# A change to a kernel

A Trainium2 kernel in raw Bass. Each change is traced through the code before it is run; then its result is given, and at the end why.

## The inputs

From the reference program:

~~~python
D_MODEL = 1024
BATCH = 1
SEQ = 1024
DEPTH = 1
D_MIX = D_MODEL
ATT_HEADS = 8
ATT_KV_HEADS = 2
ATT_HEAD_DIM = D_MIX // 16
ATT_WIDTH = ATT_HEADS * ATT_HEAD_DIM
ATT_KV_WIDTH = ATT_KV_HEADS * ATT_HEAD_DIM
WINDOW = 128
MLSTM_HEADS = 4
MLSTM_WIDTH = D_MIX - ATT_WIDTH
MLSTM_HEAD_DIM = MLSTM_WIDTH // MLSTM_HEADS
MLSTM_CHUNK = 64
QK_CONV_WIDTH = 4
IN_COLS = ATT_WIDTH + 2 * ATT_KV_WIDTH + 4 * MLSTM_WIDTH + 2 * MLSTM_HEADS
X_HEADS = 4
X_HEAD_DIM = D_MODEL // X_HEADS
MEM_LEN = 256
D_FF = 2816
FFN_CONV_WIDTH = 3
RMS_EPS = 1e-6
NEG_BIG = -1e30
CHUNK = 64
HEAD_DIM = 64
D_RWKV = 512
D_ATT = 512
D_MIX_2 = D_RWKV + D_ATT
N_RWKV_HEADS = D_RWKV // HEAD_DIM
N_ATT_HEADS = D_ATT // HEAD_DIM
LORA_W = 64
LORA_A = 64
N_LEFT_CHUNKS = 8
BAND = (N_LEFT_CHUNKS + 1) * CHUNK
REL_CLIP = 128
N_REL = CHUNK + REL_CLIP
GN_EPS = 64e-5
D_SHIFT = 4 * D_RWKV + LORA_W + LORA_A
D_IN = D_SHIFT + 4 * D_ATT
_drawn_inputs = setup_inputs
def setup_inputs(seed=0):
    out = dict(first_inputs(seed))
    for name, value in second_inputs(seed + 1).items():
        if name != "x":
            out[name + "_2"] = value
    return out
def setup_inputs(seed=0):
    import zlib
    import numpy as np
    out = dict(_drawn_inputs(seed))
    spreads = {}
    factors = {'norm_mix_g': 6.933,
     'conv_qk_b': 41.621,
     'attn_sinks': 38.528,
     'norm_xattn_g': 8.0,
     'norm_mem_g': 8.0,
     'norm_ffn_g': 3.826,
     'conv_ffn_b': 5.488,
     'norm_final_g': 2.873,
     'b_ada_2': 4.604,
     'w2_2': 5.276,
     'k_k_2': 200.0,
     'k_a_2': 17.404,
     'lnx_g_2': 12.647,
     'lnx_b_2': 64.0,
     'q_norm_g_2': 22.724,
     'k_norm_g_2': 22.964,
     'rel_bias_2': 30.922}
    for name, (base, spread) in spreads.items():
        noise = np.random.default_rng([zlib.crc32(name.encode()), seed]).standard_normal(out[name].shape)
        drawn = base * np.exp(spread * noise) if base else spread * noise
        out[name] = jnp.asarray(drawn.astype(out[name].dtype))
    for name, factor in factors.items():
        out[name] = (out[name] * factor).astype(out[name].dtype)
    return out
~~~

## The kernel

This version passes the check below. Parts that the changes do not touch are left out, as marked.

~~~python
from contextlib import ExitStack
import concourse.bass as bass
from concourse import mybir
F32 = mybir.dt.float32
F32R = mybir.dt.float32r
TOTAL = 52736
ALU = mybir.AluOpType
ACT = mybir.ActivationFunctionType
AX = mybir.AxisListType
MUL, ADD, SUB, MAX, MIN = ALU.mult, ALU.add, ALU.subtract, ALU.max, ALU.min
EH = 0.6065306597126334
SC = 0.25 * 128.0 ** -0.5
NSLOT = 4
# ... lines 14 to 17 left out
    at = 0
# ... lines 19 to 22 left out
NCOLS = _lay(COLS, [("g_mix", 8), ("g_x", 8), ("g_mem", 8), ("g_ffn", 8), ("g_fin", 8), ("g_n2", 8), ("c", 8),
                    ("b_ada", 24), ("convw", 32), ("convb", 8), ("fw", 66), ("fb", 22), ("mu", 17), ("w0", 4),
                    ("a0", 4), ("kk", 4), ("ka", 4), ("rk", 4), ("qng", 1), ("kng", 1), ("bg", 1), ("gmin", 1), ("gexp", 1)])
NROWS = _lay(ROWS, [("sinks", 8), ("lng", 512), ("lnb", 512)])
NCST = _lay(CST, [("I", 128), ("ones", 128), ("bo", 2), ("mst", 128), ("selh", 512), ("selp", 512)])
NSMALL = 800 + -(NCOLS + NROWS + NCST) % 16
X0 = NCOLS + NROWS + NCST + 32 + NSMALL
PIECES = [X0, 8192, 2048 * NSLOT, 16384, (TOTAL - X0 - 32768) // 16 * 16]
G0 = X0 + 8192
W0 = G0 + NSLOT * 2048
# ... lines 33 to 35 left out
        self.take, self.sems, self.n, self.value, self.marks, self.strict = take, {}, {}, {}, {}, False
# ... lines 37 to 40 left out
    def on(self, name, *event, by=1):
        self.n[name] = self.n.get(name, 0) + by
        assert self.value.setdefault((name, *event), self.n[name]) == self.n[name], (name, event)
        return self.sem(name), by
    def also(self, name, *event):
        assert self.value.setdefault((name, *event), self.n[name]) == self.n[name], (name, event)
    def at(self, name, *event):
        assert not self.strict or (name, *event) in self.value, (name, event)
        return self.sem(name), self.value.get((name, *event), 1)
    def mark(self, engine, name):
        self.marks[engine, name] = {n: v for n, v in self.n.items() if n.endswith("." + engine)}
# ... lines 52 to 69 left out
    def wait_ge(self, sem, value):
        if self.seen.get(id(sem), 0) < value:
            self.seen[id(sem)] = value
            self.eng.wait_ge(sem, value)
# ... lines 74 to 76 left out
        self.free = [[i, [], 0.0] for i in items]
    def take(self):
        return tuple(self.free.pop(0)[0:2])
    def give(self, item, *events):
        self.free.append([item, list(events), 0.0])
        Places.given.append(self.free[-1])
    def soonest(self, n, never):
        return self.free[n - 1][2] if len(self.free) >= n else never
def v3(ap, k):
    return ap.rearrange("p (k n) -> p k n", k=k)
# ... lines 87 to 100 left out
class Memory:
    def __init__(self, nc, ctx, d):
        self.SB, self.SR, self.d = [], [], d
        for i, n in enumerate(PIECES):
            with nc.sbuf_tensor(f"SB{i}", [128, n], F32) as t:
                self.SB.append(t)
            self.SR.append(ctx.enter_context(nc.sbuf_tensor(f"SR{i}", [128, n], F32R)))
# ... lines 108 to 111 left out
        at = 0
# ... lines 113 to 129 left out
    def f32(self, a, n):
        return self.seen(self.SB, a, n)
# ... lines 132 to 135 left out
    def col(self, name, i=0, n=1):
        o = COLS[name][0] + i
        return self.fixed["cols"][:, o:o + n]
# ... lines 139 to 144 left out
    def pair(self, b):
        return self.PS[:, 1024 * b:1024 * b + 1024]
    def bank(self, b):
        return self.PS[:, 512 * b:512 * b + 512]
    def parts(self, a, b, n=512):
        hi, lo = ([self.f32r(o + k * n, n) for k in range(8)] for o in (a, b))
        fhi, flo = ([self.f32(o + k * n, n) for k in range(8)] for o in (a, b))
        return hi, lo, fhi, flo, self.f32(a, 8 * n)
# ... lines 153 to 161 left out
    def first(self):
        work, f32, small = self.work, self.f32, self.small
        self.xh = [[f32(X0 + 4096 * h + 512 * k, 512) for k in range(8)] for h in range(2)]
        self.xs = [[self.XT[:, k, 512 * h:512 * h + 512] for k in range(8)] for h in range(2)]
        self.aqT, self.akT = v3(work(8192, 4096), 4), work(12288, 1024)
        self.avt = v3(work(13312, 1024), 8)
        self.mqk = [work(14336 + 1024 * m, 1024) for m in range(8)]
        self.mva = work(22528, 4128).rearrange("p (t h e) -> p t h e", t=8, h=4)
        self.mo = v3(work(26656, 4096), 4)
        self.pads_m = [work(30752, 516), work(31268, 516)]
        self.tmp = work(31784, 512)
# ... lines 173 to 178 left out
        self.R = [f32(X0 + 1024 * i, 1024)[0:4, :] for i in range(6)]
# ... lines 180 to 183 left out
        self.XA = [self.akT, work(13312, 1024)]
        self.Cb = [v3(work(31784, 516), 4), v3(work(6144, 516), 4)]
        self.hbuf = [work(0, 1024), work(1024, 1024)]
        self.memT = [work(28672 + 256 * k, 256) for k in range(8)]
# ... lines 188 to 193 stand in the diff
        self.HM = self.parts(W0 + 30720, W0 + 28672, 256)
        self.H2 = [self.HB, self.HA]
        self.pads_f = [work(6144, 514), work(6658, 514)]
        place = [W0 + (16384 + 1024 * m if m < 16 else 1024 * (m - 16)) for m in range(22)]
        self.ghi, self.glo, self.gf = ([g(a + o, 512) for a in place]
                                       for g, o in ((self.f32r, 512), (self.f32r, 0), (f32, 0)))
    def second(self):
        work, f32, small = self.work, self.f32, self.small
        part = lambda a, b: [tiles(v3(x, 4)) for x in (work(a, 2048), b)]
# ... lines 203 to 209 left out
        self.av = [f32(G0 + 2048 * u + 1024 * i, 1024) for u in (2, 3) for i in range(2)]
# ... lines 211 to 218 left out
        self.lo, self.hsq = work(31746, 512), work(32258, 512)
# ... lines 220 to 233 left out
        hs = lambda h: slice(512 * h, 512 * h + 512)
# ... lines 235 to 237 left out
class Job:
    def __init__(self, name, w, c0, cn, count, src, ready, step, drain, N=512, K=8, cut=8, rows=128, dst=None,
                 view=None, func=ACT.Copy, scale=1.0, wait=(), half=0, base=0):
        self.name, self.w, self.c0, self.cn, self.count, self.src, self.ready = name, w, c0, cn, count, src, ready
        self.step, self.drain, self.N, self.K, self.cut, self.rows, self.dst = step, drain, N, K, cut, rows, dst
        self.view, self.func, self.scale, self.half, self.base = view or (lambda ps: ps), func, scale, half, base
        self.wait = wait if callable(wait) else lambda t: list(wait)
        self.staged, self.aside = {}, dst == "aside"
        if self.aside:
            self.dst, self.wait = (lambda t: self.staged[t][0]), (lambda t: self.staged[t][1])
class Norm:
    def __init__(self, src, ready, gain, parts, free=(), T=512, bias=None, to=None, extra=()):
        self.src, self.ready, self.gain, self.hi, self.lo, self.sq = src, ready, gain, parts[0], parts[1], parts[2]
        self.to, self.squares = to or parts[3], parts[4]
        self.split, self.free, self.T, self.bias, self.extra = to is None, list(free), T, bias, list(extra)
class Scaling:
    def __init__(self, src, ready, free, col, dst, at, l2=False, late=()):
        self.src, self.ready, self.free, self.col, self.at = src, ready, list(free), col, at
        self.dst, self.l2, self.late = dst, l2, list(late)
def normed(tag):
    return lambda k: [("rms.v", "lo", tag, k)]
def tables(m):
    d, jobs = m.d, {}
    def job(name, *a, **k):
        jobs[name] = Job(name, *a, **k)
    hs = lambda h: slice(512 * h, 512 * h + 512)
    UP = lambda e, name: [("upto", e, name)]
# ... lines 265 to 276 stand in the diff
        job(f"mo{h}", w, 2304, 128, 4, src, ok, "copy", "gemm.a", cut=2, func=ACT.Tanh, scale=0.5,
            dst=lambda t, h=h: m.mo[:, t, hs(h)])
        job(f"out{h}", d["w_out"], 0, 128, 8, m.MX[h], lambda k, h=h: [("mix.v", "lo", h, k)], "add", "gemm.v",
            cut=4 if h else 8, dst=lambda t, h=h: m.xs[h][t], wait=lambda t: [("x", 7)], half=h)
        job(f"q{h}", d["wq"], 0, 128, 8, m.H2[h], normed(f"x{h}"), "copy", "gemm.a",
            dst=lambda t, h=h: m.qx[:, t, hs(h)], wait=UP("pe", "kv0"))
        job(f"o{h}", d["wo"], 0, 128, 8, m.H2[h], lambda k, h=h: [("cross.v", "lo", n) for n in range(4 * h, 4 * h + 4)],
            "add", "gemm.v", dst=lambda t, h=h: m.xs[h][t], half=h,
            wait=lambda t, h=h: [("gemm.v", "ev", f"out{h}", t)])
        job(f"ug{h}", d["w_up"], 0, 128, 22, m.HB, normed(f"ffn{h}"), "conv_f", "gemm.a", half=h,
            dst=lambda t: m.gf[t], wait=UP("pe", "down0" if h else "o1"))
        job(f"uu{h}", d["w_up"], 2816, 128, 22, m.HB, normed(f"ffn{h}"), "up", "gemm.v", half=h)
        job(f"down{h}", d["w_down"], 0, 128, 8, (m.ghi, m.glo), lambda k, h=h: [("ffn.v", "lo", h, k)], "add",
            "gemm.v", K=22, dst=lambda t, h=h: m.xs[h][t], half=h,
            wait=lambda t, h=h: [("gemm.v", "ev", f"o{h}", t)])
        w, src, ok = d["w_in2"], m.H2[h], normed(f"n2{h}")
        job(f"av{h}2", w, 3200, 512, 4, src, ok, "copy", "gemm.a", half=h, dst="aside")
        for j in range(4):
            for name, c0, step, drain in (("bq", 2176, "copy", "gemm.a"), ("bk", 2688, "copy", "gemm.a"),
                                          ("bg", 3712, "swish", "gemm.v")):
                job(f"{name}{h}{j}", w, c0 + 128 * j, 128, 1, src, ok, step, drain, cut=1, half=h, dst="aside")
        for name, c0, count, dst, base in (("lo", 2048, 1, [[m.lo], [m.lo]], 16), ("r", 0, 4, m.rr, 0), ("k", 512, 4, m.kk, 4),
# ... lines 299 to 301 left out
            else:
                job(f"{name}{h}", w, c0, 128, count, src, ok, "shift", "gemm.a", cut=1 if h else 2, half=h, base=base,
                    wait=([("pre.pe", "kn", 3)] if name in "kv" else UP("pe", "gemm0")) if h else UP("pe", "down1"),
                    dst=lambda t, dst=dst, h=h: dst[h][t])
        job(f"fin{h}", d["w_out2"], 0, 128, 8, m.OP2[h], lambda k, h=h: [("fin.v", "lo", h, k)], "out", "gemm.v",
            cut=8 if h else 2, half=h)
    job("kx", d["wkv"], 0, 128, 8, m.HM, normed("mem"), "copy", "gemm.a", N=256, dst=lambda t: m.kx[:, t, :],
        wait=UP("pe", "kv0"))
    for c in range(2):
        job(f"vx{c}", d["wkv"], 1024 + 512 * c, 512, 2, m.HM, normed("mem"), "copy", "gemm.a",
            dst=lambda t, c=c: m.vx[:, t, 512 * c:512 * c + 512], wait=UP("pe", "kv0"))
    col = lambda name: lambda k: m.col(name, k)
# ... lines 314 to 320 stand in the diff
                   [*mldone, ("upto", "a", "parts"), ("upto", "v", "parts")]),
        "x1": Norm(m.xs[1], added("out1"), col("g_x"), m.HA, UP("pe", "kv0")),
        "ffn0": Norm(m.xs[0], added("o0"), col("g_ffn"), m.HB, UP("pe", "o0")),
        "ffn1": Norm(m.xs[1], added("o1"), col("g_ffn"), m.HB, UP("pe", "up0")),
    }
    for h in range(2):
        free = UP("pe", ("up1", "down1")[h])
        norms[f"fin{h}"] = Norm(m.xs[h], added(f"down{h}"), col("g_fin"), m.H2[h], free, to=m.xs[h])
# ... lines 329 to 344 left out
def chain(*streams):
    rest = []
    for g in streams:
        ended = False
        while not ended:
            steps, ended = advance(g)
            if isinstance(steps, float):
                yield steps
                continue
            rest += steps
            if not ended:
                yield rest
                rest = []
    return rest
def staggered(units, depth):
    units, live = list(units), []
# ... lines 361 to 385 left out
def work(step):
# ... lines 387 to 415 left out
    if name[:6] == "gates_":
        return {"gates_f": [("pe", 1.8), ("a", 1.2)], "gates_log": [("a", 4.0), ("v", 0.7)],
                "gates_scan": [("v", 4.6)], "gates_max": [("v", 2.8)], "gates_exp": [("a", 1.1), ("v", 2.4), ("a", 2.1)],
# ... lines 419 to 425 stand in the diff
        "rms_rcp": [("v", 3.4)], "hs_sq": [("a", 0.65)],
        "hs_sum": [("pe", 0.9)], "hs_fin": [("v", 0.2), ("a", 1.5), ("v", 0.2)], "hs_t": [("pe", 0.45), ("v", 0.7)],
        "hs_o": [("pe", 0.86), ("v", 0.75)], "lora_t": [("a", 1.9)], "lora": [("pe", 0.9), ("a", 0.75), ("a", 0.75)],
# ... lines 429 to 438 left out
class Order:
    def __init__(self, m):
        self.m = m
        self.jobs, self.norms, self.heads = tables(m)
# ... lines 443 to 445 left out
        self.busy, self.now, self.done = dict.fromkeys(("pe", "v", "a", "g"), 0.0), 0.0, set()
        self.pairs, self.banks = Places([0, 1]), Places([4, 5, 6, 7])
# ... lines 448 to 450 left out
    def emit(self, *steps):
        self.steps += steps
    def run(self, g):
        ended = False
        while not ended:
            steps, ended = advance(g)
            self.steps += steps
# ... lines 458 to 466 left out
    def flow(self, main, *sides):
        sides = [[self.busy["pe"], i, g, False] for i, g in enumerate(sides)]
        live = sides + ([[0.0, len(sides), main, True]] if main else [])
        while live:
            pe = self.busy["pe"]
            s = min(live, key=lambda s: (max(s[0], pe), s[1]))
            self.now = max(s[0], pe)
            Places.given = []
            try:
                steps = next(s[2])
            except StopIteration as e:
                live.remove(s)
                steps = e.value or []
            if isinstance(steps, float):
                s[0] = steps
                if s[3] or len(live) == 1:
                    self.busy["pe"] = max(pe, min(steps, *[x[0] for x in live if x is not s] or [steps]))
                continue
            end = late = ready = 0.0 if s[3] else self.now
            for step in steps:
                if step[0] == "slab" and not self.slabs[step[1]][5]:
                    self.steps.append(step)
                    continue
                chained = step[0][:3] == "ev_" or step[0] == "hs_sum"
                self.steps.append(step)
                late = max(late, self.placed(step, end if chained else ready))
                if step[0] not in ("pre_x", "pre_add", "pre_i"):
                    end = late
            for x in Places.given:
                x[2] = max([self.busy.get(e[0].split(".")[-1], late) for e in x[1]], default=late)
            if not s[3]:
                s[0] = end + 0.2
    def room(self, *needs):
# ... lines 500 to 504 left out
    def after(self, *names):
        while not self.done.issuperset(names):
            yield self.now + 0.5
    def mark(self, name):
        self.steps.append(("mark", name))
    def slab(self, w, k0, kn, c0, cn, parts=True):
        self.slabs.append((w, k0, kn, c0, cn, parts))
        return len(self.slabs) - 1
# ... lines 513 to 524 left out
    def drained(self, j, t, b, q):
        self.banks.give(b, (j.drain, "ev", j.name, t))
        if j.aside:
            i, free = self.stage.take()
            j.staged[t] = (self.m.staging[i], free, i)
            if j.name[:2] not in ("bq", "bk"):
                event = {"shift": ("shift.a", "silu") if j.name[0] == "g" else ("shift.v", "o")}.get(j.step, (j.drain, "ev"))
                self.store(i, j, t, *event, j.name, t)
        if j.step in ("conv_m", "conv_f", "shift"):
            self.conv += 1
            if j.step == "conv_m":
                self.pending += [("conv_t", j, t), ("conv_o", j, t)]
            return ("ev_" + j.step, j, t, b, q, self.conv - 1)
        return ("ev_" + j.step, j, t, b, q)
    def gemmT(self, name, first=0, count=None):
# ... lines 540 to 577 left out
    def rms(self, tag, room=lambda *needs: ()):
        n = self.norms[tag]
        yield [("rms_sq", tag)]
        yield [("rms_add", tag, 0)]
        yield [("rms_add", tag, 1), ("rms_add", tag, 2)]
        yield from room((self.banks, 1))
        b, free = self.banks.take()
        self.banks.give(b, ("rms.v", "mean", tag))
        yield [("rms_sum", tag, b, free)]
        yield from room((self.pairs, 1))
        b, free = self.pairs.take()
        steps = [("rms_rcp", tag, b, free)]
        for k in range(8):
            steps.append(("rms_out", tag, k, b))
            if k % 2 and k < 7:
                yield steps
                steps = []
        self.pairs.give(b, ("rms.v", "o", tag, 7))
        self.done.add(tag)
        return steps
    def ada(self):
        for i in range(12):
            while self.tile < 5 + 3 * i:
                yield self.now + 0.5
            yield from self.room((self.banks, 2))
            b, free = self.banks.take()
            q = self.slab(self.m.d["w_ada"], 0, 8, 256 * i, 256, False)
            self.banks.give(b, ("ada.v", "row", i))
            yield [("slab", q), ("ada_mm", i, b, free, q)]
            yield from self.room((self.banks, 1))
            b, free = self.banks.take()
            self.banks.give(b, ("ada.v", "mod", i))
            yield [("ada_t", i, b, free)]
        self.done.add("ada")
        yield [("ada_end",)]
# ... lines 613 to 617 left out
        b, free = self.pairs.take()
# ... lines 619 to 628 left out
        b, free = self.pairs.take()
# ... lines 630 to 634 left out
        b, free = self.banks.take()
# ... lines 636 to 639 left out
    def windows(self, units):
        while units:
            yield from self.window(*units.pop(0))
    def attended(self):
        yield from self.after(*[("win", u) for u in range(16)])
        self.done.add("att")
        yield [("mark", "att")]
    def gate_logs(self):
        for h in range(2):
            yield from self.after(f"gate{h}", "ha")
            yield [("gates_log", h)]
    def gates(self):
        yield from self.after("g")
        yield from self.room((self.pairs, 1))
        b, free = self.pairs.take()
        self.pairs.give(b, ("gates.v", "m"))
        yield [("gates_f", b, free)]
        yield [("gates_scan", b)]
        yield [("gates_max",)]
        yield [("gates_exp",)]
        yield from self.room((self.banks, 1))
        b, free = self.banks.take()
        self.banks.give(b, ("gates.v", "mc"))
        yield [("gates_t", b, free)]
        self.done.add("gates")
    def mlstm(self, *heads):
        for h in heads:
# ... lines 667 to 676 left out
            for c in range(8):
                yield from self.room((self.banks, 1 + (c < 7)))
                b, free = self.banks.take()
                b2, free2 = self.banks.take() if c < 7 else (None, None)
                if c < 7:
                    self.banks.give(b2, ("ml.v", "C", h, c))
                yield [("ml_c", h, c, b, free, b2, free2)]
                self.banks.give(b, ("ml.v", "h", h, c))
                yield [("ml_h", h, c, b)]
            yield from self.room((self.pairs, 1))
# ... lines 687 to 692 stand in the diff
            self.P.give(i, ha)
        for i in range(2):
            self.PT.give(i, ha)
        self.done.add("ha")
        yield [("mark", "ha"), ("alibi",)]
        yield from self.after("mix1")
    def flagged(self, name, *steps):
        self.done.add(name)
        yield list(steps)
    def cross(self, n):
        b, free = self.pairs.take()
# ... lines 704 to 707 left out
        b, free = self.pairs.take()
# ... lines 709 to 712 left out
        b, free = self.pairs.take()
# ... lines 714 to 727 left out
    def head_norm(self, tag, places):
# ... lines 729 to 731 left out
        b, bfree = places.take()
# ... lines 733 to 737 left out
        b, free = places.take()
# ... lines 739 to 752 left out
        before = f"qk{h}{j - 1}" if j else "qk03" if h else "kk0"
# ... lines 754 to 779 left out
        banks = [(2 * got[a * (n > 3)][0] + a * (n < 4), got[a * (n > 3)][1]) for a in range(2)]
        p = [self.P.take() for _ in range(2)]
        st = self.stat()
        for i, (b, free) in enumerate(got):
# ... lines 784 to 822 left out
        b, free = places.take()
# ... lines 824 to 889 left out
        b, free = P8.take()
# ... lines 891 to 941 left out
    def opens(self):
# ... lines 943 to 953 left out
        self.done.add("open")
    def split_pairs(self):
        self.eight = Places([])
        for _ in range(2):
            i, free = self.pairs.take()
            for b in range(2):
# ... lines 960 to 976 stand in the diff
        self.mark("parts")
        self.run(T("out0"))
        self.emit(("mem_load",))
        self.together(T("out1"), chain(self.rms("mem"), self.rms("x0")))
        self.mark("kv0")
        self.together(chain(T("kx"), N("vx0"), N("vx1")), self.rms("x1"))
        self.mark("kv")
        self.run(T("q0"))
# ... lines 985 to 1012 left out
        self.pairs, self.P, self.PT = Places([]), Places([]), Places([])
        units = [(j, n) for j in range(4) for n in range(8)]
# ... lines 1015 to 1018 left out
        self.banks = self.eight
        for i, free, _ in self.pairs.free:
# ... lines 1021 to 1028 left out
def tensor_program(pe, w, m, S, o):
    on, at, bank, pair, cs = S.on, S.at, m.bank, m.pair, m.cs
# ... lines 1031 to 1033 left out
    def mm(j, b, free, q, ka, kb):
        _, k0, kn, _, cn, _ = o.slabs[q]
        out = bank(b)[0:j.rows, 0:j.N]
        whi, wlo = m.slot_hi(q % NSLOT, kn, cn), m.slot_lo(q % NSLOT, kn, cn)
        hi, lo = j.src[0:2]
# ... lines 1039 to 1050 left out
    def mmN(j, got, q, ka, kb):
        _, k0, kn, _, cn, _ = o.slabs[q]
        whi, wlo = m.slot_hi(q % NSLOT, kn, cn), m.slot_lo(q % NSLOT, kn, cn)
        w.wait_ge(*at("split.v", q))
        for t, (b, free) in enumerate(got):
# ... lines 1056 to 1060 left out
            for k in range(ka, kb):
                hi, lo = j.src[0][k][:, sl], j.src[1][k][:, sl]
# ... lines 1063 to 1068 left out
    def rms_sum(tag, b, free):
# ... lines 1070 to 1075 left out
    def ada_mm(n, b, free, q):
        view = m.slot_raw(q % NSLOT, 8, 256)
        w.wait_ge(*at(f"slot{q % NSLOT}", q))
        w.wait_ge(*at("ada.a", "c"))
# ... lines 1080 to 1086 left out
    def ada_t(n, b, free):
        ps = half(n % 2)
        w.wait_ge(*at("ada.v", "row", n))
        for e in S.each(free):
            w.wait_ge(*e)
        pe.matmul(bank(b)[ps, 0:4], m.arow, m.I[:, 0:128:32], start=True, stop=True).then_inc(*on("ada.pe", "t", n))
    def win_s(n, jp, b, free, p, pfree, st):
# ... lines 1094 to 1101 stand in the diff
            for a in range(2):
                i = pe.matmul(s[:, 2 * a + jj, 0:W], m.aqT[64 * a:64 * a + 64, 2 * jp + jj, n * 128:(n + 1) * 128],
                              m.akT[64 * a:64 * a + 64, (n + 1) * 128 - W:(n + 1) * 128], start=True, stop=True)
        i.then_inc(*on("win.pe", "s", n, jp))
    def win_t(n, jp, b, free, p, q, qfree):
        nk = 2 if n else 1
        P = v3(m.Pv[p], 4)
# ... lines 1109 to 1134 left out
    def gates_f(b, free):
# ... lines 1136 to 1146 left out
        for q, (src, ready) in enumerate(((c1, ("gates.v", "c1")), (iR, ("gates.a", "ws")), (fR, ("gates.a", "em")))):
# ... lines 1148 to 1278 left out
        for _, free in banks:
# ... lines 1280 to 1324 left out
        half = cp // 4
# ... lines 1326 to 1447 left out
    do = dict(mark=lambda name: S.mark("pe", name), mm=mm, mmN=mmN, rms_sum=rms_sum, ada_mm=ada_mm, ada_t=ada_t, win_s=win_s,
# ... lines 1449 to 1457 left out
def vector_program(v, w, m, S, o):
    on, at, bank, pair, small = S.on, S.at, m.bank, m.pair, m.small
    split = [0]
    def slab(q):
        limit = min(q + 3, o.wall if q < o.wall else len(o.slabs))
        while split[0] < limit:
            p = split[0]
            split[0] += 1
            _, _, kn, _, cn, parts = o.slabs[p]
            if parts:
                a = G0 + 2048 * (p % NSLOT)
# ... lines 1469 to 1474 stand in the diff
        for e in S.each(j.wait(t)):
            w.wait_ge(*e)
        v.tensor_scalar(j.dst(t), bank(b)[0:8, :], m.col("bg")[0:8, :], None, ADD).then_inc(
            *on("gemm.v", "ev", j.name, t))
    def ev_add(j, t, b, q):
        w.wait_ge(*at("gemm.pe", q))
        for e in S.each(j.wait(t)):
            w.wait_ge(*e)
        v.tensor_tensor(j.dst(t), bank(b), j.dst(t), ADD).then_inc(*on("gemm.v", "ev", j.name, t))
    def ev_swish(j, t, b, q):
        w.wait_ge(*at("gemm.a", "tanh", j.name, t))
        v.scalar_tensor_tensor(out=j.dst(t), in0=j.dst(t), scalar=1.0, in1=bank(b), op0=ADD, op1=MUL).then_inc(
            *on("gemm.v", "ev", j.name, t))
    def conv(j, t, c, K, pads, weight, bias, tail):
        pad, out, first = pads[c % 2], j.dst(t), K - 1
        if j.half:
            w.wait_ge(*at("conv.v", "tail", j.name[:-1] + "0", t))
            v.tensor_copy(pad[:, 0:first], tail).then_inc(*on("conv.v", "head", j.name, t))
# ... lines 1493 to 1507 left out
    def ev_conv_m(j, t, b, q, c):
# ... lines 1509 to 1519 left out
        v.tensor_tensor(g, bank(b), g, MUL).then_inc(*on("gemm.v", "ev", j.name, t))
        w.wait_ge(*at("ffn.a", "hi", j.half, t))
        v.tensor_tensor(m.glo[t], g, m.ghi[t].bitcast(F32), SUB).then_inc(*on("ffn.v", "lo", j.half, t))
# ... lines 1523 to 1548 left out
    def rms_add(tag, i):
        n = o.norms[tag]
        part = lambda k, c: n.squares[:, k * n.T:(k + c) * n.T]
        if i < 2:
            w.wait_ge(*at("rms.a", "sq", tag, 4 * i + 3))
            v.tensor_tensor(part(4 * i, 2), part(4 * i, 2), part(4 * i + 2, 2), ADD).then_inc(*on("rms.v", "add", tag, i))
        else:
            w.wait_ge(*at("rms.v", "add", tag, 1))
            v.tensor_tensor(part(0, 2), part(0, 2), part(4, 2), ADD).then_inc(*on("rms.v", "add4", tag))
            w.wait_ge(*at("rms.v", "add4", tag))
            v.tensor_tensor(part(0, 1), part(0, 1), part(1, 1), ADD).then_inc(*on("rms.v", "add", tag, 2))
    def rms_sum(tag, b, free):
        n = o.norms[tag]
        w.wait_ge(*at("rms.pe", "sum", tag))
        v.tensor_scalar(n.sq[0], bank(b)[:, 0:n.T], 1.0 / 1024, 1e-6, MUL, ADD).then_inc(*on("rms.v", "mean", tag))
    def rms_rcp(tag, b, free):
        n = o.norms[tag]
        w.wait_ge(*at("rms.a", "root", tag))
# ... lines 1567 to 1572 stand in the diff
            w.wait_ge(*at("rms.a", "hi", tag, i))
            v.tensor_tensor(n.lo[i], n.to[i], n.hi[i].bitcast(F32), SUB).then_inc(*on("rms.v", "lo", tag, i))
        w.wait_ge(*at("cols", 0))
        w.wait_ge(*at("rms.v", "inv", tag))
        for e in S.each([*n.free, *n.extra]):
            w.wait_ge(*e)
        v.scalar_tensor_tensor(out=n.to[k], in0=n.src[k], scalar=n.gain(k), in1=pair(b)[:, 0:n.T], op0=MUL,
                               op1=MUL).then_inc(*on("rms.v", "o", tag, k))
# ... lines 1581 to 1584 left out
    def ada_mm(n, b, free, q):
        w.wait_ge(*at("gemm.pe", q))
        if n:
            w.wait_ge(*at("ada.pe", "t", n - 1))
        v.tensor_copy(m.arow, bank(b)[:, 0:64]).then_inc(*on("ada.v", "row", n))
    def ada_t(n, b, free):
# ... lines 1591 to 1642 left out
    def gates_scan(b):
        iR, _, bR, mR, c1, wi = m.R
# ... lines 1645 to 1727 left out
        hi, lo = m.MX[h][0:2]
# ... lines 1729 to 1734 left out
        mx, nm, sm, _ = stats(st, 4)
# ... lines 1736 to 1756 left out
        v.tensor_tensor(crossed(1, n), h8(pair(b)), crossed(0, n).bitcast(F32), SUB).then_inc(*on("cross.v", "lo", n))
# ... lines 1758 to 1767 left out
            v.tensor_scalar(st, bank(b)[:, 0:n], 1.0 / 64, 1e-6, MUL, ADD).then_inc(*on("hs.v", "mean", tag))
# ... lines 1769 to 1883 left out
    def pre_kn(cp, got):
        KN = m.per[cp % 2]["KN"]
# ... lines 1886 to 1908 left out
    def pre_turn(cp, l, got):
        w.wait_ge(*at("pre.pe", "turn", cp, l))
        for a in range(2):
            T = heads(m.per[cp % 2]["KN"][:, 0:512], a)
            w.wait_ge(*(at("pre.v", "T", cp, l - 1, a) if l else at("pre.v", "T", cp)))
            v.tensor_tensor(T, h4(bank(got[a][0])[:, 0:256]), T, ADD).then_inc(*on("pre.v", "T", cp, l, a))
# ... lines 1915 to 1960 left out
    def seq_var(cp):
        st = small[:, 672 + 16 * (cp % 2):688 + 16 * (cp % 2)]
        w.wait_ge(*at("seq.a", "sq", cp))
# ... lines 1964 to 1966 left out
    def seq_norm(cp):
        y, st = m.ych[cp % 2], small[:, 672 + 16 * (cp % 2):688 + 16 * (cp % 2)]
        w.wait_ge(*at("seq.a", "root", cp))
        v.reciprocal(st[:, 8:16], st[:, 8:16]).then_inc(*on("seq.v", "v3", cp))
        w.wait_ge(*at("seq.v", "v3", cp))
# ... lines 1972 to 1975 left out
        v.tensor_tensor(m.rr4[cp // 4][:, :, chunk(cp, 0, 128)], h4(bank(b)), h4(m.ggb[cp % 2]), MUL).then_inc(
            *on("seq.v", "yr", cp))
    def fin_part(h, k, mark):
# ... lines 1979 to 1985 stand in the diff
              ml_e=ml_e, ml_q=ml_q, ml_s=ml_s, ml_c=ml_c, ml_h=ml_h, ml_o=ml_o, win_p=win_p, mix_parts=mix_parts, cross_s=cross_s,
              cross_t=cross_t, cross_o=cross_o, hs_fin=hs_fin, hs_t=hs_t, hs_o=hs_o, band_s=band_s,
# ... lines 1988 to 1990 left out
    for name, *args in o.steps:
        if name in do:
            do[name](*args)
def scalar_program(a, w, m, S, o):
    on, at, bank, pair, small = S.on, S.at, m.bank, m.pair, m.small
    split = [0]
    def load():
        for name in ("cst", "cols", "rows"):
            a.dma_start(m.fixed[name], m.d[name]).then_inc(*on(name, 0, by=16))
    def slab(q):
        limit = min(q + 3, o.wall if q < o.wall else len(o.slabs))
        while split[0] < limit:
            p = split[0]
            split[0] += 1
            _, _, kn, _, cn, parts = o.slabs[p]
            if parts:
                at_ = G0 + 2048 * (p % NSLOT)
                w.wait_ge(*at(f"slot{p % NSLOT}", p))
                a.activation(m.f32r(at_ + 1024, kn * cn), m.f32(at_, kn * cn), ACT.Copy).then_inc(*on("split.a", p))
    def ev_copy(j, t, b, q):
        w.wait_ge(*at("gemm.pe", q))
        for e in S.each(j.wait(t)):
            w.wait_ge(*e)
        src = j.view(bank(b)[0:j.rows, 0:j.cn if j.cn != 128 or j.name.startswith("av") else j.N])
        a.activation(j.dst(t), src, j.func, scale=j.scale).then_inc(*on("gemm.a", "ev", j.name, t))
    def ev_swish(j, t, b, q):
        w.wait_ge(*at("gemm.pe", q))
        for e in S.each(j.wait(t)):
            w.wait_ge(*e)
        a.activation(j.dst(t), bank(b), ACT.Tanh, scale=0.5).then_inc(*on("gemm.a", "tanh", j.name, t))
    def ev_conv_m(j, t, b, q, c):
        w.wait_ge(*at("gemm.pe", q))
# ... lines 2023 to 2030 stand in the diff
    def ev_conv_f(j, t, b, q, c):
        w.wait_ge(*at("gemm.pe", q))
        for e in S.each([("conv.v", "pad", "u", c - 2)] if c > 1 else [("upto", "pe", "o1")]):
            w.wait_ge(*e)
        a.activation(m.pads_f[c % 2][:, 2:514], bank(b), ACT.Copy).then_inc(*on("gemm.a", "ev", j.name, t))
        w.wait_ge(*at("conv.v", "tap", j.name, t, 2))
        a.activation(j.dst(t), j.dst(t), ACT.Silu).then_inc(*on("conv.a", "silu", j.name, t))
    def ev_up(j, t, b, q):
        w.wait_ge(*at("gemm.v", "ev", j.name, t))
        a.activation(m.ghi[t], m.gf[t], ACT.Copy).then_inc(*on("ffn.a", "hi", j.half, t))
    def ev_shift(j, t, b, q, c):
# ... lines 2042 to 2044 left out
        a.activation(m.pads_s[c % 2][:, 1:513], bank(b), ACT.Copy).then_inc(*on("gemm.a", "ev", j.name, t))
        if j.name[0] == "g":
            w.wait_ge(*at("shift.v", "o", j.name, t))
            a.activation(j.dst(t), j.dst(t), ACT.Silu).then_inc(*on("shift.a", "silu", j.name, t))
# ... lines 2049 to 2060 left out
    def rms_sum(tag, b, free):
# ... lines 2062 to 2064 left out
    def rms_out(tag, k, b):
# ... lines 2066 to 2073 left out
    def ada_c():
# ... lines 2075 to 2098 left out
    def gates_f(b, free):
# ... lines 2100 to 2119 left out
        a.activation(fR, mR, ACT.Exp, scale=-1.0).then_inc(*on("gates.a", "em"))
# ... lines 2121 to 2149 left out
        mx, nm, sm, _ = stats(st, 4)
# ... lines 2151 to 2160 left out
        hi = v3(m.f32r(W0 + (0 if n // 4 else 8192), 4096), 8)[:, :, 128 * (n % 4):128 * (n % 4) + 128]
# ... lines 2162 to 2170 left out
        a.activation(m.hsq, s.src[j], ACT.Square, scale=s.col(j) if s.l2 else 1.0).then_inc(*on("hs.a", "sq", tag, j))
# ... lines 2172 to 2181 left out
    def band_x(j, n, a_, p, st):
        P = m.Pv3[p][:, 0:128 * min(5, n + 1)]
        _, nm, sm, _ = stats(st, 2)
# ... lines 2185 to 2209 left out
        a.activation(C, B, ACT.Exp, scale=EH).then_inc(*on("prep.a", "6", half, j))
        w.wait_ge(*at("prep.v", "5", half, j))
        a.activation(B, B, ACT.Exp, scale=-EH).then_inc(*on("prep.a", "7", half, j))
        a.activation(A, A, ACT.Exp, scale=-EH).then_inc(*on("prep.a", "8", half, j))
# ... lines 2214 to 2228 left out
    def pre_v(cp, got):
        NVR = m.per[cp % 2]["NVR"]
        w.wait_ge(*at("pre.pe", "v", cp))
        for i in range(2):
            a.activation(NVR[:, 512 * i:512 * i + 512], bank(got[i][0]), ACT.Copy).then_inc(*on("pre.a", "nv", cp, i))
    def seq_u(cp, par, b, free):
# ... lines 2235 to 2238 left out
        a.activation(m.Us[ps, :], bank(b)[ps, :], ACT.Copy).then_inc(*on("seq.a", "u", cp, par))
    def seq_sq(cp):
# ... lines 2241 to 2243 left out
        a.activation(m.Zt, m.ych[cp % 2], ACT.Square).then_inc(*on("seq.a", "sq", cp))
# ... lines 2245 to 2247 left out
        a.activation(st[:, 8:16], st[:, 8:16], ACT.Sqrt).then_inc(*on("seq.a", "root", cp))
    def fin_part(h, k, mark):
        for e in ("pe", "v", "a"):
# ... lines 2251 to 2257 stand in the diff
              cross_s=cross_s, cross_t=cross_t, cross_o=cross_o, hs_sq=hs_sq, hs_fin=hs_fin, band_x=band_x,
              band_t=band_t, lora_t=lora_t, lora=lora, prep_a=prep_a, pre_x=pre_x, pre_v=pre_v,
              seq_u=seq_u, seq_sq=seq_sq, seq_var=seq_var, fin_part=fin_part)
    for name, *args in o.steps:
        if name in do:
            do[name](*args)
def gpsimd_program(g, w, m, S, o):
    on, at = S.on, S.at
    def load():
# ... lines 2267 to 2292 left out
    do = dict(mark=lambda name: S.mark("g", name), load=load, prep_a=prep_a, prep_b=prep_b, seq_gain=seq_gain)
    for name, *args in o.steps:
        if name in do:
            do[name](*args)
def sync_program(sp, w, m, S, o):
# ... lines 2298 to 2307 stand in the diff
            p = fetched[0]
            fetched[0] += 1
            wt, k0, kn, c0, cn, _ = o.slabs[p]
            if p >= NSLOT:
                w.wait_ge(*at("gemm.pe", p - NSLOT))
            if p >= o.wall:
                w.wait_ge(*at("band.pe", *{o.wall: ("s", 2, 7), o.wall + 1: ("s", 3, 7)}.get(p, ("o", 3, 7))))
            src = wt[k0 * 128:(k0 + kn) * 128, c0:c0 + cn].rearrange("(k p) n -> p k n", p=128)
            sp.dma_start(m.slot_raw(p % NSLOT, kn, cn), src).then_inc(*on(f"slot{p % NSLOT}", p, by=16))
    def alibi():
        for e in S.upto("pe", "ha"):
            w.wait_ge(*e)
        sp.dma_start(m.alib, d["alibi"]).then_inc(*on("alib", 0, by=16))
    def gates_f(b, free):
        for e in S.upto("pe", "g"):
            w.wait_ge(*e)
        sp.dma_start(m.R[5], d["reset128"]).then_inc(*on("rs128", 0, by=16))
# ... lines 2325 to 2347 left out
        for name, to, what in (("lw", m.lw, "lora"), ("rs64", m.rs64, "reset64"), ("m2", m.m2, "m2")):
# ... lines 2349 to 2375 left out
    def band_load(j):
# ... lines 2377 to 2383 left out
        for i, name in enumerate(("bq", "bk")):
            for h in range(2):
                sp.dma_start(m.atts[j % 2][i][:, 512 * h:512 * h + 512], m.aside(name, h, j)[:, 0, :]).then_inc(
                    *on(f"bl{j % 2}", name, h, j, by=16))
        for h in range(2):
            sp.dma_start(m.yaT[:, j, 512 * h:512 * h + 512], m.aside("bg", h, j)[:, 0, :]).then_inc(
                *on(f"bl{j % 2}", "bg", h, j, by=16))
        sp.dma_start(v3(m.BTs[j % 2], 2), v3(d["band"][:, 1280 * j:1280 * j + 1280], 2)).then_inc(
            *on(f"bl{j % 2}", j, by=16))
    def back(h):
        for e in ("pe", "v", "a", "g"):
            for x in S.upto(e, "rec"):
                w.wait_ge(*x)
        for k in range(8):
            sp.dma_start(m.back[h][k], m.spilled[:, k, 512 * h:512 * h + 512]).then_inc(*on(f"back{h}", k, by=16))
# ... lines 2399 to 2405 stand in the diff
        if name in do:
            do[name](*args)
PROGRAMS = (tensor_program, vector_program, scalar_program, gpsimd_program, sync_program)
def build(nc, d):
    with ExitStack() as ctx:
        m = Memory(nc, ctx, d)
        S = Signals(lambda name: ctx.enter_context(nc.semaphore(name.replace(".", "_"))))
# ... lines 2413 to 2418 left out
        def _(eng):
            tensor_program(eng, Once(eng), m, S, o)
        @block.vector
        def _(eng):
            vector_program(eng, Once(eng), m, S, o)
        @block.scalar
        def _(eng):
            scalar_program(eng, Once(eng), m, S, o)
        @block.gpsimd
        def _(eng):
            gpsimd_program(eng, Once(eng), m, S, o)
        @block.sync
        def _(eng):
            sync_program(eng, Once(eng), m, S, o)
def host_layout(inputs):
# ... lines 2434 to 2479 left out
    ok = (dist >= 0) & (dist < 128)
    alibi = np.concatenate([np.where(ok, -slopes[h] * dist, -1e30) for jp in range(2)
# ... lines 2482 to 2497 left out
    hi = (p[:, None] >= 64)
# ... lines 2499 to 2528 left out
~~~

## The check

Each version is built for the chip and then run in the instruction-level simulator with its race detector on. The run must end, and the outputs must be finite and agree with the reference within bounds. A version can fail by a data race, a semaphore race, a deadlock, NaN or inf, wrong values, a read of memory that it has not written, or a refusal by the build. The simulator fills memory that was never written with NaN and refuses most reads of bytes that still belong to an earlier tile.

## Change 1, to the kernel above

~~~diff
--- before.py
+++ after.py
@@ -188,6 +188,7 @@
         self.qx, self.kx, self.vx = v3(work(16384, 8192), 8), v3(work(24576, 2048), 8), v3(work(26624, 2048), 2)
         self.Pv2, self.PTv2 = [work(28672, 1024), work(29696, 1024)], [work(30720, 1024), work(31744, 1024)]
         self.mixs = tiles(self.aqT) + self.mqk[0:4]
+        self.RAW = self.parts(W0 + 18432, W0 + 14336)
         self.HA0, self.HX = self.parts(W0 + 4096, W0), self.parts(X0, X0 + 4096)
         self.MX = [self.parts(W0 + 18432, W0 + 18432 + 4096), self.parts(W0, W0 + 4096)]
         self.HB, self.HA = self.parts(W0 + 8192, W0 + 8192 + 4096), self.parts(W0, W0 + 4096)
@@ -265,12 +266,13 @@
     for h in range(2):
         src, ok = (m.HA0, m.HX)[h], normed(f"mix{h}")
         w = d["w_in"]
-        job(f"aq{h}", w, 0, 128, 4, src, ok, "copy", "gemm.a", scale=0.125, dst=lambda t, h=h: m.aqT[:, t, hs(h)])
-        job(f"ak{h}", w, 512, 128, 1, src, ok, "copy", "gemm.a", dst=lambda t, h=h: m.akT[:, hs(h)])
+        first = (src, ok, "copy", "gemm.a") if h else (m.RAW, lambda k: [("raw.v", "lo", k)], "scaled", "gemm.v")
+        job(f"aq{h}", w, 0, 128, 4, *first, scale=0.125, dst=lambda t, h=h: m.aqT[:, t, hs(h)])
+        job(f"ak{h}", w, 512, 128, 1, *first, dst=lambda t, h=h: m.akT[:, hs(h)])
         job(f"av{h}", w, 640, 128, 4, src, ok, "copy", "gemm.a", dst=lambda t, h=h: m.avt[:, 4 * h + t, :])
         job(f"gate{h}", w, 2816, 8, 1, src, ok, "gate", "gemm.v", rows=8, dst=lambda t, h=h: m.gate8[h],
             wait=UP("pe", "ha") if h else [])
-        job(f"mqk{h}", w, 768, 128, 8, src, ok, "conv_m", "gemm.a", cut=2, half=h,
+        job(f"mqk{h}", w, 768, 128, 8, src, ok, "conv_m", "gemm.a", cut=2, half=h, wait=[] if h else UP("pe", "raw"),
             dst=lambda t, h=h: m.mqk[t][:, hs(h)])
         job(f"mv{h}", w, 1792, 512, 4, src, ok, "copy", "gemm.a", view=lambda ps: h4(ps),
             dst=lambda t, h=h: m.mva[:, 4 * h + t, :, 0:128])
@@ -314,7 +316,7 @@
     mldone = [("upto", e, "ml") for e in ("pe", "v", "a")]
     added = lambda name: lambda k: [("gemm.v", "ev", name, k)]
     norms = {
-        "mix0": Norm(m.xh[0], lambda k: [("xh0", 0)], col("g_mix"), m.HA0),
+        "mix0": Norm(m.xh[0], lambda k: [(f"xp{k // 2}", 0)], col("g_mix"), m.HA0),
         "mix1": Norm(m.xh[1], lambda k: [("xh1", 0)], col("g_mix"), m.HX, UP("v", "mix0")),
         "mem": Norm(m.memT, lambda k: [("mem", 0)], col("g_mem"), m.HM, mldone, T=256),
         "x0": Norm(m.xs[0], added("out0"), col("g_x"), m.HB,
@@ -419,7 +421,7 @@
                 "gates_t": [("pe", 2.6), ("v", 0.3)]}[name]
     return {
         "slab": [("a", 1.05), ("v", 1.22)], "ev_copy": [("a", 0.6)], "ev_swish": [("a", 0.6), ("v", 0.75)],
-        "ada_mm": [("pe", 1.0), ("v", 0.2)], "ada_t": [("pe", 0.1), ("v", 0.1)], "ev_gate": [("v", 0.7)], "ev_conv_m": [("a", 0.6), ("v", 2.9)],
+        "ada_mm": [("pe", 1.0), ("v", 0.2)], "ada_t": [("pe", 0.1), ("v", 0.1)], "ev_gate": [("v", 0.7)], "ev_scaled": [("v", 0.75)], "ev_conv_m": [("a", 0.6), ("v", 2.9)],
         "conv_t": [("a", 0.65)], "conv_o": [("v", 0.7)],
         "ev_add": [("v", 0.7)], "ev_out": [("v", 0.75)], "rms_sq": [("a", 5.0)], "rms_add": [("v", 1.25)],
         "rms_sum": [("pe", 0.9), ("v", 0.7), ("a", 1.9)],
@@ -687,6 +689,15 @@
             b, free = self.pairs.take()
             self.pairs.give(b, ("ml.v", "mix", h))
             yield [("ml_o", h, b, free)]
+    def begun(self):
+        yield self.busy["v"]
+        b, free = self.banks.take()
+        self.banks.give(b, ("rms.v", "mean", "mix0"))
+        yield [("rms_sum", "mix0", b, free)]
+        b, free = self.pairs.take()
+        self.pairs.give(b, ("rms.v", "o", "mix0", 7))
+        self.done.add("normed")
+        yield [("rms_rcp", "mix0", b, free), *[("rms_out", "mix0", k, b) for k in range(8)], ("mark", "mix0"), ("ada_c",)]
     def opened(self):
         ha = ("upto", "pe", "ha")
         for i in range(3):
@@ -960,17 +971,18 @@
                 self.eight.give(2 * i + b, *free)
     def compose(self):
         self.emit(("load",))
-        self.run(self.rms("mix0"))
-        self.emit(("ada_c",))
-        self.mark("mix0")
+        for k in range(8):
+            self.emit(("raw", k), *[("rms_add", "mix0", i) for i in {5: [0], 7: [1, 2]}.get(k, [])])
+        self.busy.update(pe=14.0, v=25.0, a=24.0)
         T, N = self.gemmT, self.gemmN
-        proj_a = lambda h: chain(T(f"aq{h}"), T(f"ak{h}"), N(f"av{h}"))
+        proj_q = lambda h: chain(T(f"aq{h}"), T(f"ak{h}"))
         proj_m = lambda h: chain(T(f"gate{h}"), T(f"mqk{h}"), N(f"mv{h}"), T(f"mo{h}"))
         self.P, self.PT = Places([]), Places([])
         units = [(n, jp) for n in range(8) for jp in range(2)]
-        self.flow(chain(proj_a(0), proj_m(0), self.opened(), proj_a(1), self.flagged("a1"), proj_m(1),
+        self.flow(chain(proj_q(0), self.flagged("raw", ("mark", "raw"), ("load_x1",)), self.after("normed"), N("av0"), proj_m(0), self.opened(),
+                        proj_q(1), N("av1"), self.flagged("a1"), proj_m(1),
                         self.flagged("g", ("mark", "g"))),
-                  self.gates(), self.gate_logs(), self.ada(), self.rms("mix1", self.room), *[self.windows(units) for _ in range(3)], self.attended(),
+                  self.begun(), self.gates(), self.gate_logs(), self.ada(), chain(self.after("normed"), self.rms("mix1", self.room)), *[self.windows(units) for _ in range(3)], self.attended(),
                   self.mlstm(0, 2), self.mlstm(1, 3))
         self.mark("ml")
         self.emit(("x_again",), ("mix_parts", 0), ("mix_parts", 1))
@@ -1094,8 +1106,8 @@
         W = 256 if n else 128
         s = v3(pair(b), 4)
         for h in (0, n // 4):
-            w.wait_ge(*at("gemm.a", "ev", f"ak{h}", 0))
-        w.wait_ge(*at("gemm.a", "ev", f"aq{n // 4}", 2 * jp + 1))
+            w.wait_ge(*at(o.jobs[f"ak{h}"].drain, "ev", f"ak{h}", 0))
+        w.wait_ge(*at(o.jobs[f"aq{n // 4}"].drain, "ev", f"aq{n // 4}", 2 * jp + 1))
         for e in S.each(free):
             w.wait_ge(*e)
         for jj in range(2):
@@ -1469,6 +1481,23 @@
                 w.wait_ge(*at("split.a", p))
                 v.tensor_tensor(m.f32r(a, kn * cn), m.f32(a, kn * cn), m.f32r(a + 1024, kn * cn).bitcast(F32),
                                 SUB).then_inc(*on("split.v", p))
+    def raw(k):
+        hi, lo, _, to, _ = m.RAW
+        def low(i):
+            w.wait_ge(*at("raw.a", "hi", i))
+            v.tensor_tensor(lo[i], to[i], hi[i].bitcast(F32), SUB).then_inc(*on("raw.v", "lo", i))
+        w.wait_ge(*at("cols", 0))
+        w.wait_ge(*at(f"xp{k // 2}", 0))
+        v.tensor_scalar(to[k], m.xh[0][k], m.col("g_mix", k), None, MUL).then_inc(*on("raw.v", "g", k))
+        if k:
+            low(k - 1)
+        if k == 7:
+            low(7)
+    def ev_scaled(j, t, b, q):
+        w.wait_ge(*at("gemm.pe", q))
+        w.wait_ge(*at("raw.v", "inv"))
+        v.scalar_tensor_tensor(out=j.dst(t), in0=bank(b), scalar=j.scale, in1=m.tmp, op0=MUL, op1=MUL).then_inc(
+            *on("gemm.v", "ev", j.name, t))
     def ev_gate(j, t, b, q):
         w.wait_ge(*at("gemm.pe", q))
         w.wait_ge(*at("cols", 0))
@@ -1567,6 +1596,9 @@
         for e in S.each(free):
             w.wait_ge(*e)
         v.reciprocal(pair(b)[:, 0:n.T], n.sq[0]).then_inc(*on("rms.v", "inv", tag))
+        if tag == "mix0":
+            w.wait_ge(*at("rms.v", "inv", tag))
+            v.tensor_copy(m.tmp, pair(b)[:, 0:512]).then_inc(*on("raw.v", "inv"))
     def rms_out(tag, k, b):
         n = o.norms[tag]
         def low(i):
@@ -1979,7 +2011,7 @@
         hi, lo = m.OP2[h]
         w.wait_ge(*at("fin.a", "hi", h, k))
         v.tensor_tensor(lo[k], m.src2[h][k], hi[k].bitcast(F32), SUB).then_inc(*on("fin.v", "lo", h, k))
-    do = dict(mark=lambda name: S.mark("v", name), slab=slab, ev_gate=ev_gate, ev_add=ev_add, ev_swish=ev_swish,
+    do = dict(mark=lambda name: S.mark("v", name), slab=slab, raw=raw, ev_scaled=ev_scaled, ev_gate=ev_gate, ev_add=ev_add, ev_swish=ev_swish,
               ev_conv_m=ev_conv_m, conv_o=conv_o, ev_conv_f=ev_conv_f, ev_up=ev_up, ev_shift=ev_shift, ev_out=ev_out, rms_add=rms_add,
               rms_sum=rms_sum, rms_rcp=rms_rcp, rms_out=rms_out, ada_mm=ada_mm, ada_t=ada_t, ada_end=ada_end, win_s=win_s, win_t=win_t,
               gates_log=gates_log, gates_scan=gates_scan, gates_max=gates_max, gates_exp=gates_exp, gates_t=gates_t,
@@ -2023,8 +2055,15 @@
         if c > 1:
             w.wait_ge(*at("conv.v", "pad", "m", c - 2))
         a.activation(m.pads_m[c % 2][:, 3:515], bank(b), ACT.Copy).then_inc(*on("gemm.a", "ev", j.name, t))
+    def raw(k):
+        hi, n = m.RAW[0], o.norms["mix0"]
+        w.wait_ge(*at(f"xp{k // 2}", 0))
+        a.activation(n.sq[k], n.src[k], ACT.Square).then_inc(*on("rms.a", "sq", "mix0", k))
+        w.wait_ge(*at("raw.v", "g", k))
+        a.activation(hi[k], m.RAW[3][k], ACT.Copy).then_inc(*on("raw.a", "hi", k))
     def conv_t(j, t):
         w.wait_ge(*at("conv.v", "tap", j.name, t, 3))
+        w.wait_ge(*at("gemm.v", "ev", "ak0", 0))
         if j.half or t:
             w.wait_ge(*at("conv.v", "o", *((j.name, t - 1) if t else ("mqk0", 7))))
         a.activation(m.tmp, j.dst(t), ACT.Tanh, scale=0.5).then_inc(*on("conv.a", "tanh", j.name, t))
@@ -2251,7 +2290,7 @@
             for x in S.upto(e, mark):
                 w.wait_ge(*x)
         a.activation(m.OP2[h][0][k], m.src2[h][k], ACT.Copy).then_inc(*on("fin.a", "hi", h, k))
-    do = dict(mark=lambda name: S.mark("a", name), load=load, slab=slab, ev_copy=ev_copy, ev_swish=ev_swish,
+    do = dict(mark=lambda name: S.mark("a", name), load=load, slab=slab, raw=raw, ev_copy=ev_copy, ev_swish=ev_swish,
               ev_conv_m=ev_conv_m, conv_t=conv_t, ev_conv_f=ev_conv_f, ev_up=ev_up, ev_shift=ev_shift, ev_out=ev_out, rms_sq=rms_sq,
               rms_sum=rms_sum, rms_out=rms_out, ada_c=ada_c, win_x=win_x, win_t=win_t, win_o=win_o, gates_f=gates_f,
               gates_log=gates_log, gates_exp=gates_exp, ml_x=ml_x, ml_k=ml_k, ml_c=ml_c, mix_parts=mix_parts,
@@ -2298,10 +2337,12 @@
     on, at, d = S.on, S.at, m.d
     fetched = [0]
     def load():
-        for h in range(2):
-            sp.dma_start(v3(m.f32(X0 + 4096 * h, 4096), 8),
-                         d["xT"][:, 512 * h:512 * h + 512].rearrange("(k p) n -> p k n", p=128)).then_inc(
-                *on(f"xh{h}", 0, by=16))
+        for i in range(4):
+            sp.dma_start(v3(m.f32(X0 + 1024 * i, 1024), 2),
+                         d["xT"][256 * i:256 * i + 256, 0:512].rearrange("(k p) n -> p k n", p=128)).then_inc(*on(f"xp{i}", 0, by=16))
+    def load_x1():
+        sp.dma_start(v3(m.f32(X0 + 4096, 4096), 8), d["xT"][:, 512:1024].rearrange("(k p) n -> p k n", p=128)).then_inc(
+            *on("xh1", 0, by=16))
     def slab(q):
         limit = min(q + 4, o.wall if q < o.wall else len(o.slabs))
         while fetched[0] < limit:
@@ -2399,7 +2440,7 @@
     def end():
         w.wait_ge(*at("out", 1, 7))
         sp.nop()
-    do = dict(mark=lambda name: S.mark("sp", name), load=load, slab=slab, alibi=alibi, gates_f=gates_f,
+    do = dict(mark=lambda name: S.mark("sp", name), load=load, load_x1=load_x1, slab=slab, alibi=alibi, gates_f=gates_f,
               x_again=x_again, mem_load=mem_load, spill=spill, consts=consts, store=store, g_load=g_load,
               load_av=load_av, band_load=band_load, back=back, end=end)
     for name, *args in o.steps:
~~~

### Trace

1. Hunks in order.
- `m.RAW`: hi at W0+18432..22528, lo at W0+14336..18432.
- Jobs `aq0` and `ak0`: source RAW, step "scaled", drain "gemm.v". `mqk0` gains `UP("pe","raw")`.
- Norm mix0 waits on xp0..xp3.
- `work` gains an `ev_scaled` cost.
- New generator `begun`: one bank, one pair, rms_sum, rms_rcp, rms_out, mark mix0, ada_c.
- `compose`: raw steps, `busy` set to pe=14, v=25, a=24, and a new flow list.
- `win_s`: waits follow each job's drain.
- Vector: `raw`, `ev_scaled`, and a copy of the reciprocal to `m.tmp`.
- Scalar: `raw`, and `conv_t` waits for ak0.
- Sync: four xp loads, and `load_x1` later.

2. Does RAW overlap live data? `self.mqk = [work(14336 + 1024 * m, 1024) ...]` covers 14336..22528, which is exactly RAW. aqT is 8192..12288, akT ends at 13312 and avt at 14336, so the new evacuations miss RAW. HA0 is 0..8192, also disjoint. mqk0's first evacuation needs its own `gemm.pe` value. Those matmuls follow aq0's and ak0's on the PE, and MATMULs complete in program order by the Trainium skill's TensorE page. The overwrite is ordered even before the added mark is counted.

3. The raw loop, k=0: scalar squares x0 into HA0's hi. Vector writes `to[0]` and increments raw.v. Scalar waits for "g",0 and writes hi[0].
At k=1, vector does "g",1 and then `low(0)`, waiting for raw.a 1. A middle trip, k=4, does "g",4 and `low(3)`.
At k=7 it does "g",7, `low(6)` and `low(7)`. Neither engine needs a later step of the other. `low` overwrites its own `to` only after the scalar copy of it. hi is read by the PE after raw.v "lo", which follows raw.a, so that chain is complete.

4. Sums: `{5: [0], 7: [1, 2]}` puts rms_add 0 after raw 5, needing squares 0..3, and 1 and 2 after raw 7, needing squares 4..7. All are issued. Their reads and writes stay in HA0's hi, disjoint from RAW. This closes.

5. Loads: xp i covers two 512-wide blocks at X0+1024i from rows 256i..256i+255. k // 2 matches them for k=0, 3 and 7. `load_x1` fills X0+4096, and mix1's reads wait for `("xh1", 0)`. mix1 is held by `self.after("normed")`, and "normed" is added as `begun` hands over its last list. mix1's squares fall on xh0, and the norm's free event is `UP("v", "mix0")`, marked after the last rms_out. The left-out rms_sq applies it or not; nothing printed contradicts it.

6. Operands: `ev_scaled` has one PSUM tensor (bank) and one SBUF tensor (`m.tmp`), which is legal for VectorE. tmp is written by the copy after rms_rcp. The first conv_t overwrite waits for `("gemm.v","ev","ak0",0)`, after the last reader on the in-order vector semaphore. This closes on that line.

7. win_s: for n=0 it waits for gemm.v ak0 and aq0. For n=5, `n // 4` is 1 and the drain is gemm.a. Names and semaphores agree.

8. Where does `raw.v "inv"` stand in the vector stream against its first waiter? Vector walks `for name, *args in o.steps` strictly in order. ev_scaled does `w.wait_ge(*at("raw.v", "inv"))`. The only increment is inside rms_rcp for mix0, issued by the same engine. Any ev_scaled placed before that rms_rcp blocks it for ever.

9. The flow by hand. pe=14 and all sides start at 14.0. `begun` has index 0 and runs first, reaching `yield self.busy["v"]`, which is 25.0. That float sets `s[0] = 25.0`. Gates, logs, ada, mix1, windows and mlstm poll their conditions and move to 14.5 or so. main has key (14, last) and is next: `chain(T("aq0"), ...)`. Its lists are emitted while pe is below 25.

10. Does the first main list carry tile 0's evacuation? gemmT's body is left out. The printed flow says `chained = step[0][:3] == "ev_" or ...` and starts such a step at `end`, the latest end of the steps before it in the same list. That fits a list of slab, mm, ev for one tile. aq0 keeps the default cut=8, so nothing printed divides its tile. A tile is 8 k-blocks of N=512; with three products per block (hi·hi and two crosses), that is 24 matmuls of about 0.22 µs, some 5 µs. The lists would be emitted near 14, 19 and 24, and `begun` only after that.

11. Could deferral by one tile save it? With ev0 in the list of mm1, that list is emitted near 19, still before 25, unless the slab's vector time pushes pe past 25. But mm is placed at `ready`, which is 0.0 for main, so it starts at 14. Only a hold-back of several tiles inside gemmT would avoid the inversion. `pending` is the visible hold-back, and it takes conv_t and conv_o only.

12. The resulting stream on vector: raw 0..7, slab splits, ev_scaled(aq0,0) with its gemm.pe wait met, then a wait for "inv". Behind it stand vector's rms_sum mean and rms_rcp. The PE can issue rms_sum for mix0, but scalar's root needs `rms.v mean`, which vector never reaches. Splits for later slabs stop too, so the PE stops at `split.v`. Scalar waits for the mean. All of them stand.

13. Remaining: `begun` takes a bank and a pair without `room`. Early on only aq0/ak0 tiles use banks, and no window has a pair, so take succeeds. ada_c comes after the mark. ada_mm waits for `ada.a "c"`, and ada starts only at tile 5, by which time `begun` has run. No second fault here.

14. Weighing: buffers, loads and operands close. The standing fault is the order of ev_scaled against the rms_rcp that feeds it on the same in-order engine. It rests on gemmT emitting an evacuation near its own matmuls, which the cost model's chaining supports but the left-out body does not show. The forecast is a hang in the opening phase. Should gemmT hold evacuations back far enough, the riskiest new access would be the m.tmp read, closed by the `raw.v "inv"` wait.

Verdict before the run: it deadlocks (chance of passing: 45 in 100).

### Result

The version deadlocked.

~~~text
DeadlockException: Deadlock detected!
simulate(): machine quiescent with 29 timeline(s) still parked — deadlock:
  core 0 I-139: parked on SemWait { wait: SyncWait { sync_type: semaphore, id: 100, ant_name: Some("split_v"), wait_mode: sem_ge_imm, wait_value: Some(4), wait_reg: None }, receive_overhead_ns: 12 }
  core 0 I-14858: parked on SemWait { wait: SyncWait { sync_type: semaphore, id: 101, ant_name: Some("raw_v"), wait_mode: sem_ge_imm, wait_value: Some(17), wait_reg: None }, receive_overhead_ns: 7 }
  core 0 I-19427: parked on SemWait { wait: SyncWait { sync_type: semaphore, id: 104, ant_name: Some("rms_v"), wait_mode: sem_ge_imm, wait_value: Some(5), wait_reg: None }, receive_overhead_ns: 8 }
[cut]
~~~

## Trying a fix

Steps 8 and 12 found this. Vector's `raw_v` target 17 is eight "g", eight "lo" and "inv"; scalar's `rms_v` target 5 is four adds and mix0's "mean"; PE's `split_v` target 4 is slab 3. The norm's steps must precede the first `ev_scaled` in `o.steps`.

~~~diff
--- before.py
+++ after.py
@@ -690,13 +690,24 @@
             self.pairs.give(b, ("ml.v", "mix", h))
             yield [("ml_o", h, b, free)]
-    def begun(self):
-        yield self.busy["v"]
+    def begun(self, g):
         b, free = self.banks.take()
         self.banks.give(b, ("rms.v", "mean", "mix0"))
-        yield [("rms_sum", "mix0", b, free)]
+        norm = [("rms_sum", "mix0", b, free)]
         b, free = self.pairs.take()
         self.pairs.give(b, ("rms.v", "o", "mix0", 7))
-        self.done.add("normed")
-        yield [("rms_rcp", "mix0", b, free), *[("rms_out", "mix0", k, b) for k in range(8)], ("mark", "mix0"), ("ada_c",)]
+        norm += [("rms_rcp", "mix0", b, free), *[("rms_out", "mix0", k, b) for k in range(8)], ("mark", "mix0"), ("ada_c",)]
+        ended = False
+        while not ended:
+            steps, ended = advance(g)
+            if not isinstance(steps, float):
+                steps = list(steps)
+                at = next((i for i, s in enumerate(steps) if s[0] == "ev_scaled"), None)
+                if norm and at is not None:
+                    steps[at:at] = norm
+                    norm = []
+                    self.done.add("normed")
+            if ended:
+                return steps
+            yield steps
     def opened(self):
         ha = ("upto", "pe", "ha")
@@ -980,8 +991,8 @@
         self.P, self.PT = Places([]), Places([])
         units = [(n, jp) for n in range(8) for jp in range(2)]
-        self.flow(chain(proj_q(0), self.flagged("raw", ("mark", "raw"), ("load_x1",)), self.after("normed"), N("av0"), proj_m(0), self.opened(),
+        self.flow(chain(self.begun(proj_q(0)), self.flagged("raw", ("mark", "raw"), ("load_x1",)), self.after("normed"), N("av0"), proj_m(0), self.opened(),
                         proj_q(1), N("av1"), self.flagged("a1"), proj_m(1),
                         self.flagged("g", ("mark", "g"))),
-                  self.begun(), self.gates(), self.gate_logs(), self.ada(), chain(self.after("normed"), self.rms("mix1", self.room)), *[self.windows(units) for _ in range(3)], self.attended(),
+                  self.gates(), self.gate_logs(), self.ada(), chain(self.after("normed"), self.rms("mix1", self.room)), *[self.windows(units) for _ in range(3)], self.attended(),
                   self.mlstm(0, 2), self.mlstm(1, 3))
         self.mark("ml")
~~~

`begun` now places the norm directly before the first `ev_scaled`, so vector issues "inv" ahead of its waiter whatever the modelled times, while tile 0's matmuls still precede `rms_sum`. Its bank and pair are reserved first with no pending events; bank 4's next user waits for a mean already queued. The risks are a left-out gemmT order that needs that bank earlier, a changed later schedule, and some fault hidden behind the hang. These leave moderate confidence. Chance of passing: 71 in 100.

The patched version deadlocked.

~~~text
DeadlockException: Deadlock detected!
simulate(): machine quiescent with 29 timeline(s) still parked — deadlock:
  core 0 I-139: parked on SemWait { wait: SyncWait { sync_type: semaphore, id: 100, ant_name: Some("split_v"), wait_mode: sem_ge_imm, wait_value: Some(4), wait_reg: None }, receive_overhead_ns: 12 }
  core 0 I-14890: parked on SemWait { wait: SyncWait { sync_type: semaphore, id: 161, ant_name: Some("split_a"), wait_mode: sem_ge_imm, wait_value: Some(4), wait_reg: None }, receive_overhead_ns: 7 }
  core 0 I-14892: parked on DeviceAcquire { device: Engine { engine: DVE, component: WAIT_STAGE }, role: OTHER, parts: DeviceParts { mask: 65535, mode: 0 } }
  core 0 I-14894: parked on DeviceAcquire { device: Engine { engine: DVE, component: WAIT_STAGE }, role: OTHER, parts: DeviceParts { mask: 65535, mode: 0 } }
[cut]
~~~

### A second try, on top of the first

The first fault is gone: counting vector's instructions from `I-14858` to `I-14890` puts it past the norm and the first `ev_scaled`, at slab 3's split, waiting for `split_a` 4. PE's `split_v` 4 is that split. Scalar's own line is cut. The first patch adds "normed" within tile 0, and `chain(self.after("normed"), self.rms("mix1", self.room))` then likely emits mix1's `rms_sq` before slab step 1. Its squares need "xh1", which `load_x1` fills only after all of `proj_q(0)`. Sync reaches it past slab step 4, whose fetch of slab 7 waits for slab 3's matmuls: a ring. Change 1 set it up by moving that load behind "raw" and gating mix1 on "normed" alone. mix1 must wait for "raw" too; this keeps the late load.

~~~diff
--- before.py
+++ after.py
@@ -994,5 +994,5 @@
                         proj_q(1), N("av1"), self.flagged("a1"), proj_m(1),
                         self.flagged("g", ("mark", "g"))),
-                  self.gates(), self.gate_logs(), self.ada(), chain(self.after("normed"), self.rms("mix1", self.room)), *[self.windows(units) for _ in range(3)], self.attended(),
+                  self.gates(), self.gate_logs(), self.ada(), chain(self.after("normed", "raw"), self.rms("mix1", self.room)), *[self.windows(units) for _ in range(3)], self.attended(),
                   self.mlstm(0, 2), self.mlstm(1, 3))
         self.mark("ml")
~~~

`flagged` adds "raw" in the same turn in which it hands over `load_x1`, so mix1's squares stand after that load in `o.steps`, and slab step 1 follows tile 0 without them. Sync reaches the load because no raw tile now depends on x1. The remaining risk is a later race or value fault that both hangs hid, or a left-out wait in `ada_c` being the real holder of scalar. The slab arithmetic favours a pass. Chance of passing: 77 in 100.

The patched version passed the check.

The run confirms that the two edits together end the hang; the second was not run alone, and the patched version was not run on a chip. They cure both orderings. The norm stands before tile 0's `ev_scaled`, so slab 3's splits wait behind it, and mix1's squares wait for all five raw tiles. That mix1's squares stood before slab step 1 was a guess at left-out lines, as was `gemmT`'s tile order. `self.after("normed")` before `N("av0")` is now redundant.

## Why change 1 failed

Two rules matter here: the first decides change 1's own run, the second that of the first try. Each engine walks `o.steps` in order, so a value must be produced before any step of the same engine that waits for it. The Trainium skill's PSUM page calls VectorE's queue strict FIFO, so a chip would hang too.

The second rule concerns a load. A step that waits for a DMA must not stand before work that the sync engine needs done before it reaches that DMA. Moving `load_x1` behind the raw tiles made it possible for mix1's squares to be such a step. "normed" says only that the norm was emitted, and the modelled times had kept it apart from tile 0 by chance.

Before the change neither order could arise. `self.run(self.rms("mix0"))` emitted the whole norm ahead of the first slab, and sync's `load` issued both halves of x first.

The trace in hindsight. The forecast was right. Steps 8 and 9 decided it: the same-engine wait on "inv", and `begun` parked until 25.0 while main starts at 14.

Steps 10 and 11 rested on the left-out `gemmT` body and an estimated tile time of some 5 µs. The emission times 14, 19 and 24 remain unconfirmed. The result settles the doubt they left: with slab 3 not split, tile 0's evacuation came before slab step 1, so nothing held it back long enough. Step 12's chain of PE at `split.v` and scalar at the mean matches the printed waits. Step 5 checked that mix1 waits for `("xh1", 0)`, but not where `load_x1` stands against mix1's squares, so step 14's statement that the loads close went further than had been shown. With `begun` as the change has it the late norm left that order untested; the first try brought it out.

To carry over. When a change makes an evacuation wait for a value that the same in-order engine produces later, check that the emission order, here set by modelled busy times in `flow`, always places the producer first. Check a postponed load in the same way: no step that waits for it may stand, in its engine's stream, ahead of work that the sync engine needs done before it issues that load. Placing every waiter behind the load in the step list is one sure way to get this.
